# A change to a kernel

A Trainium2 kernel in raw Bass. Each change is traced through the code before it is run; then its result is given, and at the end why.

## The inputs

From the reference program:

~~~python
D_MODEL = 2048
BATCH = 1
SEQ = 256
DEPTH = 1
PLE_DIM = 256
MIX_WIDTH = D_MODEL
HG_KEY = 128
HG_VAL = 128
HG_WIDTH = MIX_WIDTH // 2
HG_HEADS = HG_WIDTH // HG_KEY
ATT_HEAD_DIM = 128
ATT_WIDTH = MIX_WIDTH - HG_WIDTH
ATT_HEADS = ATT_WIDTH // ATT_HEAD_DIM
DILATED_BRANCHES = ((128, 1), (512, 4), (2048, 16))
ATT_BLOCK = 128
CHUNK = 64
D_FF = 5632
CONV_WIDTH = 3
EPS = 1e-6
IN_SIZES = (HG_WIDTH, HG_WIDTH, HG_WIDTH, HG_WIDTH, ATT_WIDTH, ATT_WIDTH, ATT_WIDTH)
IN_COLS = sum(IN_SIZES)
MEM_LEN = 256
HEAD_DIM = 128
N_CONV_GROUPS = 4
CONV_W = N_CONV_GROUPS * HEAD_DIM
CONV_K = 31
N_FOX_HEADS = 8
FOX_W = N_FOX_HEADS * HEAD_DIM
N_MEM_HEADS = 4
MEM_W = N_MEM_HEADS * HEAD_DIM
MIX_W = CONV_W + FOX_W + MEM_W
Q_BLOCK = 128
FORGET_BIAS_INIT = 2.0
D_IN = 3 * CONV_W + 4 * FOX_W + N_FOX_HEADS + 2 * MEM_W
_drawn_inputs = setup_inputs
def setup_inputs(seed=0):
    out = dict(first_inputs(seed))
    for name, value in second_inputs(seed + 1).items():
        if name != "x":
            out[name + "_2"] = value
    return out
def setup_inputs(seed=0):
    import zlib
    import numpy as np
    out = dict(_drawn_inputs(seed))
    spreads = {}
    factors = {'conv_b': 3.489,
     'mem_2': 3.391,
     'norm_g_2': 4.972,
     'mem_norm_g_2': 8.0,
     'b_f_2': 64.0,
     'conv_b_2': 39.043,
     'conv_ln_g_2': 42.152,
     'conv_ln_b_2': 171.871,
     'w_mem_kv_2': 3.228}
    for name, (base, spread) in spreads.items():
        noise = np.random.default_rng([zlib.crc32(name.encode()), seed]).standard_normal(out[name].shape)
        drawn = base * np.exp(spread * noise) if base else spread * noise
        out[name] = __import__('jax').numpy.asarray(drawn.astype(out[name].dtype))
    for name, factor in factors.items():
        out[name] = (out[name] * factor).astype(out[name].dtype)
    return out
~~~

## The kernel

This version passes the check below. Parts that the changes do not touch are left out, as marked.

~~~python
from contextlib import ExitStack
import numpy as np
import concourse.bass as bass
from concourse import mybir
F32 = mybir.dt.float32
F32R = mybir.dt.float32r
BF16 = mybir.dt.bfloat16
U8 = mybir.dt.uint8
ALU = mybir.AluOpType
ACT = mybir.ActivationFunctionType
AX_X = mybir.AxisListType.X
P = 128
T = 256
D = 2048
KT = D // P
# ... lines 16 to 23 left out
NS = 4
# ... lines 25 to 35 left out
G_OUT, U_OUT = 60, 60
# ... lines 37 to 44 left out
G_MEM, U_MEM = 290, 232
G_CG, U_CG = 298, 240
G_PW = 302
G_OUT2, U_OUT2 = 303, 244
FOX_GROUP = 4
FOX_CELLS = FOX_GROUP * P
FOX_BLOCKS = 3
# ... lines 52 to 57 stand in the diff
    at = 0
    for name, n in (("lb", HEADS), ("hgrn_norm", HEADS), ("ln_mix_post", KT), ("ln_ffn_pre", KT),
                    ("conv", 4 * 2 * FT), ("ln_ffn_post", KT), ("norm_g_2", KT), ("mem_norm_g_2", KT),
                    ("taps", GROUPS * TAPS), ("conv_b_2", GROUPS), ("conv_ln_g", GROUPS), ("conv_ln_b", GROUPS),
                    ("final_g", KT)):
        V[name] = at
        at += n
# ... lines 65 to 79 left out
def build(nc, a, out):
    with ExitStack() as ctx:
        def sem(name):
            return ctx.enter_context(nc.semaphore(name))
# ... lines 84 to 113 left out
        cols = sb("cols", [P, 32])
        dummy = sb("dummy", [P, 8])
        x_col = dummy[:, 4:6]
# ... lines 117 to 119 left out
        mult = sb("mult", [P, 3 * P], BF16)
# ... lines 121 to 129 left out
        KB = 1024
# ... lines 131 to 134 left out
        xs_mix = big[:, 0:KT, :]
# ... lines 136 to 227 left out
        y_parts = (slice(0, 4), slice(4, 8), slice(8, 10), slice(10, 12), slice(12, 14), slice(14, 16))
        h4 = over("h4", a_at, 0, [P, TILES_OUT, T])
        token_sum = over("token_sum", a_at, 12 * KB, [P, TOKEN_CELLS])
        token_sq = over("token_sq", a_at, 14 * KB, [P, TOKEN_CELLS])
        o_out = over("o_out", a_at, 16 * KB, [P, 2, D])
        token_gain = over("token_gain", big_at, 80 * KB, [P, TOKEN_CELLS])
        token_rest = over("token_rest", big_at, 82 * KB, [P, TOKEN_CELLS])
        token_gained = over("token_gained", big_at, 84 * KB, [P, 2, TOKEN_CELLS])
        assert at[0] <= nc.sbuf_top, at[0] - nc.sbuf_top
        ps = ctx.enter_context(nc.psum_tensor("ps", [P, 2, 2 * T], F32))
        ps_lev = ctx.enter_context(nc.psum_tensor("ps_lev", [P, 2, 2, T], F32))
        ps_sc = ctx.enter_context(nc.psum_tensor("ps_sc", [P, 2 * T], F32))
        ps_t = ctx.enter_context(nc.psum_tensor("ps_t", [P, 2 * T], F32))
        bank_a = ctx.enter_context(nc.psum_tensor("bank_a", [P, 2 * T], F32))
        ps_a, ps_cross = bank_a[:, 0:T], bank_a[:, T:T + P]
        bank_b = ctx.enter_context(nc.psum_tensor("bank_b", [P, 2 * T], F32))
        ps_b = bank_b[:, 0:T]
# ... lines 245 to 253 stand in the diff
            if name not in S:
                S[name] = sem(name)
# ... lines 256 to 267 stand in the diff
            return s(kind), n
        steps = {name: (kind, n * count) for kind, count, names in (
            ("square_added", KT, ("mixed_acc", "y_acc", "h3_acc", "h4_acc")),
            ("gain_put", KT, ("mixed_gain", "y_gain", "h4_gain")),
            ("residual_made", QUARTERS, ("h1_made", "h2_made")),
            ("tile_high", KT, ("xs_mem_hi", "xs_u_hi")),
            ("quarter_squared", QUARTERS, ("x_squared", "h1_sq")),
        ) for n, name in enumerate(names)}
# ... lines 276 to 279 left out
        w_hi, w_lo, w_used = sem("w_hi"), sem("w_lo"), sem("w_used")
        part_made, small_ready, out_free = sem("part_made"), sem("small_ready"), sem("out_free")
# ... lines 282 to 285 left out
        def output_made(eng, g, o, last, before):
            eng.wait_ge(*((w_used, g + 1) if o == last else (part_made, before + o + 1)))
        block = ctx.enter_context(nc.Block())
        def x_part(c):
            return slice(KT + c * KT * T // QUARTERS if c else 0, KT + (c + 1) * KT * T // QUARTERS)
        def x_pair(n):
            return slice(KT + 2 * n * T if n else 0, KT + 2 * (n + 1) * T)
# ... lines 293 to 300 left out
        def split_of(k):
            return next(n for n, (k0, k1) in enumerate(SPLITS) if k0 <= k < k1)
        def landings(i, per, start, j):
            return i * (16 * per // NS) + 16 * ((start + j) // NS + 1)
        def by_tile(t, first, tile, m, inner=1):
            return bass.AP(t.tensor, t.offset + first, [t.ap[0], (tile, 2), (2 * m, P // (2 * m)), (inner, m)])
        def key_half(t, m):
            return by_tile(t, 0, P + m, m)
        def query_half(t, m, width=P):
# ... lines 310 to 315 stand in the diff
            return G_FOX + gr * FOX_GROUP * (1 + FOX_BLOCKS)
        def fox_block(i):
            return fox_values_block(i // FOX_GROUP) + FOX_GROUP + FOX_BLOCKS * (i % FOX_GROUP)
        def fox_output(i):
            return U_FOX + FOX_BLOCKS * i
        def column(name, i, n=1):
            return vec[:, bass.ds(V[name] + i, n)]
        @block.sync
        def _(sp):
            def load(g, source, slot):
                if not (isinstance(g, int) and g <= FIRST):
                    sp.wait_ge(w_used, g - (NS - 1))
                width = source.shape[-1]
                sp.dma_start(stage[:, slot, 0:width], source).then_inc(w_landed[slot], 16)
            def load_run(start, count, source):
                n = count // NS
                with sp.Fori(0, n) as i:
# ... lines 333 to 336 left out
            def constant(dst, name, done="consts_in"):
                full = tuple(slice(None) for _ in dst.shape)
                sp.dma_start(dst[full], a[name]).then_inc(s(done), 16)
            for n, (k0, k1) in enumerate(CHUNKS):
                sp.dma_start(three[:, k0:k1, :, :], a["w_three"][:, k0:k1, :, :]).then_inc(chunk_landed(n), 16)
            load(3, a["w_a"][3 - FIRST], 3)
            load(4, a["w_a"][4 - FIRST], 0)
            sp.dma_start(vec[:, :], a["vec"]).then_inc(s("consts_in"), 16)
# ... lines 345 to 351 left out
            load_run(2 * NS, G_OUT - 2 * NS, a["w_a"][2 * NS - FIRST:G_OUT - FIRST])
            load_run(G_OUT, NS, a["w_a"][G_OUT - FIRST:G_OUT + NS - FIRST])
            sp.wait_ge(s("mix_done"), HEADS)
            for c in range(2 * QUARTERS):
                load(G_OUT + NS + c, a["w_a"][G_OUT + NS + c - FIRST], (G_OUT + NS + c) % NS)
                if c >= QUARTERS:
                    part = x_part(c - QUARTERS)
                    sp.dma_start(x_in[:, part], a["xT"][:, part]).then_inc(s("later_in"), 16)
            load_run(G_OUT + 3 * NS, G_UP - G_OUT - 3 * NS, a["w_a"][G_OUT + 3 * NS - FIRST:G_UP - FIRST])
            load_run(G_UP, NS, a["w_a"][G_UP - FIRST:G_UP + NS - FIRST])
            sp.dma_start(mem_again[:, :, :], a["memT"]).then_inc(s("later_in"), 16)
            load_run(G_UP + NS, G_DOWN - G_UP - NS, a["w_a"][G_UP + NS - FIRST:G_DOWN - FIRST])
            load_run(G_DOWN, 4, a["w_down"][0:4])
            sp.wait_ge(w_used, G_DOWN)
            sp.dma_start(p_raw[:, :, :], a["pT"]).then_inc(s("side_in"), 16)
# ... lines 367 to 369 left out
            sp.wait_ge(w_hi, G_PG + 1)
            sp.dma_start(ahead[:, :], a["w_b"][G_AHEAD - G_PE]).then_inc(w_landed[G_AHEAD % NS], 16)
            load_run(G_AHEAD + 1, G_CONV + 3 - G_AHEAD, a["w_b"][G_AHEAD + 1 - G_PE:])
            sp.wait_ge(s("h3_ready"), KT)
            sp.dma_start(bias_fox, a["bias_fox"]).then_inc(s("fox_in"), 16)
            sp.dma_start(wfg[:, :, :], a["wfg"]).then_inc(s("fox_in"), 16)
            load_run(G_CONV + 4, G_FOX + 1 - G_CONV, a["w_b"][G_CONV + 4 - G_PE:])
            sp.wait_ge(*event("c_ready"))
            sp.dma_start(a["c_rows"], cc[:, :]).then_inc(s("fox_in"), 16)
            load(G_FOX + 5, a["w_b"][G_FOX + 5 - G_PE], (G_FOX + 5) % NS)
            sp.wait_ge(s("fox_in"), 3 * 16)
            sp.dma_start(c_wide[:, :, :], a["c_rows"].rearrange("(o h) t -> o h t", o=1).to_broadcast([P, HEADS, T])).then_inc(s("fox_in"), 16)
            load_run(G_FOX + 6, G_OUT2 + NS - G_FOX - 6, a["w_b"][G_FOX + 6 - G_PE:G_OUT2 + NS - G_PE])
            sp.dma_start(token_gain[:, :], a["g_tail"].to_broadcast([P, TOKEN_CELLS])).then_inc(s("side_in"), 16)
            load_run(G_OUT2 + NS, N_BLOCKS - G_OUT2 - NS, a["w_b"][G_OUT2 + NS - G_PE:])
            features = slice(0, TILES_OUT * P)
            sp.wait_ge(*event("out_0"))
# ... lines 387 to 400 stand in the diff
            chain = Chain(act, scalar_step)
            link = chain.link
            def ahead_hi():
                act.wait_ge(w_landed[G_AHEAD % NS], landings(0, NS, G_AHEAD, 0))
                act.wait_ge(w_used, G_AHEAD - NS + 1)
                act.activation(whi[:, G_AHEAD % NS, :], ahead[:, :], ACT.Copy).then_inc(w_hi, 1)
            def hi(start, i, per, j, cells=KT):
                slot = (start + j) % NS
                act.wait_ge(w_landed[slot], landings(i, per, start, j))
                act.activation(whi[:, slot, 0:cells * P], stage[:, slot, 0:cells * P], ACT.Copy).then_inc(w_hi, 1)
            def hi_in_halves(g):
                slot = g % NS
                act.wait_ge(w_landed[slot], landings(0, NS, g, 0))
                act.activation(whi[:, slot, 0:BW // 2], stage[:, slot, 0:BW // 2], ACT.Copy).then_inc(s("part_hi"), 1)
                act.activation(whi[:, slot, BW // 2:], stage[:, slot, BW // 2:], ACT.Copy).then_inc(w_hi, 1)
            def evac(u, b, ahead=0, bank=None, blocks=1):
                act.wait_ge(w_used, u + ahead + 1)
                act.wait_ge(out_free, u + 1)
                act.activation(small[:, b, :], (ps[:, b, :] if bank is None else bank)[:, T:2 * T], ACT.Copy).then_inc(small_ready, blocks)
            def inverse_root(t, waits, done, tables=True):
# ... lines 421 to 424 left out
                act.activation(t, t, ACT.Exp, scale=-0.5).then_inc(done, 1)
            def root_tables():
                act.preload_act_table_set("natural_log_exp_and_others")
            def norm(t, name, sums):
                act.wait_ge(*event(name + "_summed"))
                link(act.activation(t, sums, ACT.Ln, scale=1.0 / D, bias=eps[:, 0:1]))
                act.activation(t, t, ACT.Exp, scale=-0.5).then_inc(event(name + "_norm")[0], 1)
            def split_hi(dst, src, done, scale=1.0):
                act.activation(dst, src, ACT.Copy, scale=scale).then_inc(step(done, 0)[0] if done in steps else s(done), 1)
# ... lines 434 to 436 left out
            act.wait_ge(out_free, FIRST)
            act.activation(dummy[:, 1:2], dummy[:, 0:1], ACT.Copy).then_inc(small_ready, FIRST)
# ... lines 439 to 442 left out
            def x_tile_hi(c):
                await_x(act, c)
                act.activation(act_a[:, c, 0:T], h[:, c, :], ACT.Copy, scale=x_gain[:, c:c + 1]).then_inc(s("xs_x_hi"), 1)
            act.wait_ge(s("xg"), WHOLE)
            act.activation(act_a[:, quarter(0), 0:T], xg[:, :, :], ACT.Copy).then_inc(s("xs_x_hi"), 1)
            squared(0)
            for k0, k1 in SPLITS:
# ... lines 450 to 453 left out
                act.activation(three_hi[:, k0:k1, :, :], three[:, k0:k1, :, :], ACT.Copy).then_inc(s("part_hi"), 1)
# ... lines 455 to 457 left out
            act.activation(whi[:, 3, BW // 2:], stage[:, 3, BW // 2:], ACT.Copy).then_inc(s("part_hi"), 1)
            act.activation(whi[:, 3, 0:BW // 2], stage[:, 3, 0:BW // 2], ACT.Copy).then_inc(w_hi, FIRST + 1)
# ... lines 460 to 466 left out
            def attention_turned(n):
                wait(act, "p_turned", n + 1)
                act.activation(pT[:, :], ps_t[:, 0:3 * P], ACT.Copy).then_inc(s("pT_ready"), 1)
            def attention_out(n):
                wait(act, "att_out", n + 1)
                for half, order in ((slice(0, P), slice(0, P)), (slice(P, T), slice(T - 1, P - 1, -1))):
                    act.activation(xs_mix[:, bass.ds(HEADS + n, 1), half], ps_b[:, order].unsqueeze(1), ACT.Copy).then_inc(s("att_hi"), 1)
            def recurrence_out(n):
                wait(act, "o_done", 2 * n + 2)
                act.activation(xs_mix[:, bass.ds(n, 1), 0:T], osb[:, :].unsqueeze(1), ACT.Copy).then_inc(s("o_hi"), 1)
            def tanh(e, x, lin, done, i, scale=1.0):
                wait(act, lin, i + 1)
                act.activation(e[:, :], x[:, :], ACT.Tanh, scale=scale).then_inc(s(done), 1)
            def turned(dst, ready):
                act.wait_ge(s(ready), 1)
                act.activation(dst, ps_t[:, 0:T].rearrange("p (a b) -> p a b", a=2), ACT.Copy).then_inc(s("values_kept"), 1)
            def values_kept(i, u):
                act.wait_ge(w_used, u + 5 + 1)
                wait(act, "hg_out", i)
                wait(act, "att_out", i)
                for t in range(2):
                    act.activation(values[:, t, :, :], ps_t[:, t * T:(t + 1) * T].rearrange("p (a b) -> p a b", a=2), ACT.Copy,
                                   scale=x_col[:, t:t + 1]).then_inc(s("values_kept"), 1)
            def attention_exp(i):
                wait(act, "att_max", i + 1)
                act.activation(sm[:, 0:P], sm[:, 0:P], ACT.Exp, bias=cols[:, 2:3]).then_inc(s("att_exp"), 1)
                act.activation(sm[:, P:3 * P], sm[:, P:3 * P], ACT.Exp, bias=cols[:, 3:4]).then_inc(s("att_exp"), 1)
            def cross(i):
                wait(act, "lev_ready", i * 5 + 5)
                act.activation(sT[:, P:2 * P], ps_cross, ACT.Copy).then_inc(s("cross_ready"), 1)
# ... lines 497 to 500 left out
            def first_head():
# ... lines 502 to 512 left out
                act.activation(x_col[:, :], ps_t[:, T:2 * T:P], ACT.Copy).then_inc(event("x_col")[0], 1)
# ... lines 514 to 518 left out
            def second_head():
# ... lines 520 to 525 left out
                act.activation(ones_r[:, :], ones[:, :], ACT.Copy).then_inc(event("ones_rounded")[0], 1)
# ... lines 527 to 542 left out
                act.wait_ge(*event("x_col"))
# ... lines 544 to 718 left out
            def split_h3(k):
                act.wait_ge(s("h3_ready"), k + 1)
                act.activation(act_a[:, bass.ds(k, 1), 0:T], h[:, bass.ds(k, 1), :], ACT.Copy,
                               scale=column("norm_g_2", k)).then_inc(s("xs_n_hi"), 1)
            def gate_blocks(i, first=False):
                for j in range(4):
# ... lines 725 to 732 left out
                    act.wait_ge(out_free, U_PG + k + 3)
# ... lines 734 to 741 left out
            for n in range(GROUPS):
# ... lines 743 to 750 left out
                if n == GROUPS - 1:
                    root_tables()
                    act.wait_ge(*event("z_abs"))
                    act.activation(z1[:, :], z1[:, :], ACT.Exp, scale=-1.0).then_inc(event("z_exp")[0], 1)
                    act.wait_ge(*event("z_exp"))
                    act.activation(z1[:, :], z1[:, :], ACT.Ln, bias=1.0).then_inc(event("z_ln")[0], 1)
                act.wait_ge(s("cv_lin"), n + 1)
                act.activation(ce[:, :], cx[:, 1, :], ACT.Tanh, scale=0.5).then_inc(s("cv_sig"), 1)
                if n == 0:
                    hi(G_CONV, 0, 0, 4)
            def fox_turned(n):
                wait(act, "fp_turned", n + 1)
                act.activation(fpT[:, 0:3 * P], ps_t[:, 0:3 * P], ACT.Copy).then_inc(s("fpT_ready"), 1)
            def fox_out(n):
                wait(act, "fo_done", n + 1)
                act.activation(xs_y[:, bass.ds(GROUPS + n, 1), 0:T], fo[:, :].unsqueeze(1), ACT.Copy).then_inc(s("fo_hi"), 1)
# ... lines 767 to 773 left out
            def tap_products(i, j):
# ... lines 775 to 777 left out
                for k in range(GROUPS):
                    act.activation(made[:, k:k + 1, :], upad[:, k:k + 1, bass.ds(4 * i + j, T)], ACT.Copy,
                                   scale=tap_column(4 * i + j, k)).then_inc(s("product_made"), 1)
# ... lines 781 to 794 left out
            def fox_values_kept(gr):
                act.wait_ge(w_used, fox_values_block(gr) + FOX_GROUP)
                wait(act, "fo_ready", gr * FOX_GROUP)
                act.wait_ge(*event("rcol_ready"))
                for t in range(2):
                    act.activation(fvfour[:, t, :], wide_banks[t], ACT.Copy, scale=cols[:, 28 + t:29 + t]).then_inc(s("fvtok_ready"), 1)
            def fox_head(i, before=None):
# ... lines 802 to 817 left out
                act.activation(fge[:, :], fgx[:, :], ACT.Tanh, scale=0.5).then_inc(s("fg_tanh"), 1)
                wait(act, "fox_max", i + 1)
                act.activation(fs[:, 0:P], fs[:, 0:P], ACT.Exp, bias=cols[:, 10:11], accum_out=cols[:, 12:13]).then_inc(s("fox_exp"), 1)
                act.activation(fs[:, P:3 * P], fs[:, P:3 * P], ACT.Exp, bias=cols[:, 11:12], accum_out=cols[:, 13:14]).then_inc(s("fox_exp"), 1)
# ... lines 822 to 826 left out
            def memory_turned(n):
                act.wait_ge(s("mp_turned"), n + 1)
                act.activation(fpT[:, :], ps_t[:, :], ACT.Copy).then_inc(s("mpT_ready"), 1)
            def memory_out(n):
                act.wait_ge(s("mo_done"), n + 1)
                act.activation(xs_y[:, GROUPS + HEADS + n, 0:T], fo[:, :], ACT.Copy).then_inc(s("mo_hi"), 1)
            for n in range(MEM_HEADS):
# ... lines 834 to 843 left out
                for t in range(2):
                    act.activation(fs[:, t * T:t * T + T], ps_sc[:, t * T:t * T + T], ACT.Exp, bias=cols[:, 20 + t:21 + t],
                                   accum_out=cols[:, 22 + t:23 + t]).then_inc(s("mem_exp"), 1)
                act.wait_ge(s("mg_lin"), n + 1)
                act.activation(fge[:, :], fgx[:, :], ACT.Tanh, scale=0.5).then_inc(s("mg_tanh"), 1)
                act.wait_ge(s("mv_turned"), n + 1)
                act.activation(fvtok[:, :, :], ps_b.rearrange("p (a b) -> p a b", a=2), ACT.Copy).then_inc(s("mvtok_ready"), 1)
            act.wait_ge(s("cl_ready"), GROUPS)
            act.activation(usq[:, :, :], uc[:, :, :], ACT.Tanh, scale=0.5).then_inc(event("cl_sig")[0], 1)
            for k in range(GROUPS):
# ... lines 854 to 857 left out
                if k == 0:
                    act.wait_ge(*event("cs_ready"))
                    act.activation(xs_cv[:, :, 0:T], uc[:, :, :], ACT.Copy).then_inc(s("xs_cv_hi"), 1)
# ... lines 861 to 863 left out
                act.activation(usq[:, k, :], sg_c[:, k, :], ACT.Tanh, scale=0.5).then_inc(s("cg_sig"), 1)
# ... lines 865 to 874 left out
            act.wait_ge(*event("rest_turned"))
            act.activation(token_rest[:, :], bank_b[:, :], ACT.Copy).then_inc(event("rest_kept")[0], 1)
            def token_root_made(half, src):
                one = slice(half, half + 1)
                squares = act.activation(token_sq[:, :], src, ACT.Square, accum_out=cols[:, 2 + half:3 + half])
                if half:
                    squares.then_inc(event("squared_1")[0], 1)
                    act.wait_ge(*event("squared_1"))
                else:
                    link(squares)
                act.wait_ge(*event("base_ready"))
# ... lines 886 to 901 stand in the diff
            link = chain.link
            def lo(start, i, per, j, cells=KT):
                dve.wait_ge(w_hi, i * per + (start + j + 1))
                slot = (start + j) % NS
                part = slice(0, cells * P)
                dve.tensor_tensor(wlo[:, slot, part], stage[:, slot, part], whi[:, slot, part].bitcast(F32),
                                  ALU.subtract).then_inc(w_lo, 1)
            def ahead_lo():
                dve.wait_ge(w_hi, G_AHEAD + 1)
                dve.tensor_tensor(wlo[:, G_AHEAD % NS, :], ahead[:, :], whi[:, G_AHEAD % NS, :].bitcast(F32),
                                  ALU.subtract).then_inc(w_lo, 1)
            def lo_in_halves(g, parts_before):
# ... lines 914 to 917 left out
                dve.tensor_tensor(wlo[:, slot, BW // 2:], stage[:, slot, BW // 2:], whi[:, slot, BW // 2:].bitcast(F32),
                                  ALU.subtract).then_inc(w_lo, 1)
            def add(u, b, dst=None, bank=None, blocks=1):
                dve.wait_ge(small_ready, u + 1)
                dve.tensor_tensor(tmp[:, b, :] if dst is None else dst, (ps[:, b, :] if bank is None else bank)[:, 0:T], small[:, b, :],
                                  ALU.add).then_inc(out_free, blocks)
            def scaled(u, b, dst, done, by=None, factor=None):
                dve.wait_ge(out_free, u + 3)
# ... lines 926 to 931 left out
            def queries_scaled(u, b):
                dve.wait_ge(out_free, u + 3)
# ... lines 934 to 939 left out
            dve.memset(dummy[:, :], 0.0).then_inc(out_free, FIRST)
            dve.memset(warm[:, :], 0.0).then_inc(out_free, 2)
# ... lines 942 to 975 left out
            dve.tensor_tensor(wlo[:, 3, 0:BW // 2], stage[:, 3, 0:BW // 2], whi[:, 3, 0:BW // 2].bitcast(F32),
                              ALU.subtract).then_inc(w_lo, FIRST + 1)
# ... lines 978 to 986 left out
            middle, half, ex = cols[:, 16:24], cols[:, 24:32], cols[:, 8:16]
# ... lines 988 to 1009 left out
            def attention_split(n):
                wait(dve, "att_hi", 2 * n + 2)
                for half, order, low in ((slice(0, P), slice(0, P), slice(T, T + P)),
                                         (slice(P, T), slice(T - 1, P - 1, -1), slice(T + P, 2 * T))):
                    dve.tensor_tensor(xs_mix[:, bass.ds(HEADS + n, 1), low], ps_b[:, order].unsqueeze(1),
                                      xs_mix[:, bass.ds(HEADS + n, 1), half].bitcast(F32), ALU.subtract).then_inc(s("att_split"), 1)
# ... lines 1016 to 1020 left out
            def recurrence_split(n):
                wait(dve, "o_hi", n + 1)
                dve.tensor_tensor(xs_mix[:, bass.ds(n, 1), T:2 * T], osb[:, :].unsqueeze(1),
                                  xs_mix[:, bass.ds(n, 1), 0:T].bitcast(F32), ALU.subtract).then_inc(s("mix_done"), 1)
# ... lines 1025 to 1050 left out
            def attention_max(i):
# ... lines 1052 to 1056 left out
                dve.tensor_scalar(cols[:, 2:4], cols[:, 0:2], -1.0, None, ALU.mult).then_inc(s("att_max"), 1)
            def attention_weights(i):
# ... lines 1059 to 1063 left out
                dve.tensor_scalar(sm[:, 0:P], sm[:, 0:P], cols[:, 6:7], None, ALU.mult).then_inc(s("p_ready"), 1)
                dve.tensor_scalar(sm[:, P:3 * P], sm[:, P:3 * P], cols[:, 7:8], None, ALU.mult).then_inc(s("p_ready"), 1)
# ... lines 1066 to 1397 left out
            def forget_gate():
                dve.wait_ge(*event("z_ln"))
# ... lines 1400 to 1409 left out
            def fox_values(gr, before=None):
                for j in range(FOX_GROUP):
                    lo(fox_values_block(gr) + j + 3, 0, 0, 0)
                    if gr == 0 and j == 0:
                        dve.wait_ge(*event("rstd_turned"))
                        dve.tensor_copy(cols[:, 28:30], bank_b[:, 0:T:P]).then_inc(event("rcol_ready")[0], 1)
# ... lines 1416 to 1419 left out
            def fox_head(i, before=None):
# ... lines 1421 to 1439 left out
                dve.tensor_scalar(cols[:, 10:12], cols[:, 8:10], -1.0, None, ALU.mult).then_inc(s("fox_max"), 1)
# ... lines 1441 to 1443 left out
                dve.tensor_scalar(fs[:, 0:P], fs[:, 0:P], cols[:, 14:15], None, ALU.mult).then_inc(s("fp_ready"), 1)
                dve.tensor_scalar(fs[:, P:3 * P], fs[:, P:3 * P], cols[:, 15:16], None, ALU.mult).then_inc(s("fp_ready"), 1)
# ... lines 1446 to 1464 left out
            for n in range(MEM_HEADS):
                u = U_MEM + 2 * n
                if n == 3:
                    dve.wait_ge(*event("usq_summed"))
# ... lines 1469 to 1476 left out
                dve.tensor_scalar(cols[:, 20:22], cols[:, 18:20], -1.0, None, ALU.mult).then_inc(s("mem_max"), 1)
# ... lines 1478 to 1482 left out
                for t in range(2):
                    dve.tensor_scalar(fs[:, t * T:t * T + T], fs[:, t * T:t * T + T], cols[:, 24 + t:25 + t], None,
# ... lines 1485 to 1496 left out
            dve.wait_ge(*event("cl_sig"))
# ... lines 1498 to 1524 left out
            def out2(i, j, ahead):
# ... lines 1526 to 1529 left out
                dve.wait_ge(out_free, u + 3)
                k = 4 * i + j
                dve.tensor_tensor(h4[:, bass.ds(k, 1), :], tmp[:, j % 2:j % 2 + 1, :], h[:, bass.ds(k, 1), :],
# ... lines 1533 to 1537 left out
            dve.wait_ge(*event("rest_turned"))
            dve.tensor_scalar(cols[:, 0:2], ps_a[:, 0:2], 1.0 / D, EPS, ALU.mult, ALU.add).then_inc(event("base_ready")[0], 1)
            def first_tokens_scaled():
                dve.wait_ge(*event("spread_0"))
                n = TILES_OUT // OUT_PARTS
                by = ps_sc[:, 0:P].unsqueeze(1).to_broadcast([P, n, P])
                for c in range(OUT_PARTS):
                    made = o_out[:, 0, tail_part(c)].rearrange("p (k t) -> p k t", t=P)
# ... lines 1546 to 1554 stand in the diff
            dve.tensor_tensor(token_sum[:, :], wide_banks[0], token_rest[:, :], ALU.add).then_inc(event("token_summed")[0], 1)
            dve.wait_ge(*event("token_summed"))
            dve.tensor_tensor(token_gained[:, 0, :], token_sum[:, :], token_gain[:, :], ALU.mult).then_inc(event("gained_0")[0], 1)
            dve.wait_ge(*step("h4_gain", TILES_OUT))
            first_tokens_scaled()
            dve.wait_ge(*event("squared_1"))
            dve.tensor_tensor(token_gained[:, 1, :], wide_banks[1], token_gain[:, :], ALU.mult).then_inc(event("gained_1")[0], 1)
            last_tokens_scaled()
        @block.gpsimd
        def _(pool):
# ... lines 1565 to 1606 left out
            squares_and_gain(KT, lambda i: mixed[:, bass.ds(i, 1), :], sq1[:, :].unsqueeze(1),
                             lambda i: pool.wait_ge(out_free, U_OUT + i + 3), "mixed", "ln_mix_post")
            pool.wait_ge(*event("h1_norm"))
            def token_norm(i, first=False):
                for q in range(4):
                    n = 4 * i + q
                    pool.wait_ge(out_free, U_UP + n + 3)
# ... lines 1614 to 1636 left out
            squares_and_gain(KT - 1, lambda i: y[:, bass.ds(i, 1), :], sq2[:, :].unsqueeze(1),
                             lambda i: pool.wait_ge(out_free, U_DOWN + i + 3), "y", "ln_ffn_post")
# ... lines 1639 to 1644 left out
            def add_tap(i, j):
                made = (sg_c, usq)[j % 2]
                for half in range(2):
                    pair = slice(2 * half, 2 * half + 2)
                    pool.wait_ge(s("product_made"), i * 16 + 4 * j + 2 * half + 2)
                    if not (isinstance(i, int) and j == 1):
                        pool.wait_ge(s("product_added"), i * 8 + 2 * (j - 1) + half - 1)
# ... lines 1652 to 1673 left out
            squares_and_gain(TILES_OUT, lambda i: h4[:, bass.ds(i, 1), :], sq4[:, 0:1, :],
                             lambda i: pool.wait_ge(s("h4_ready"), i + 1), "h4", "final_g")
        @block.tensor
        def _(pe):
# ... lines 1678 to 1682 left out
            def cells(slot, bank, xs, order, opens=True, closes=True, ready=None):
                for n, c in enumerate(order):
                    if ready is not None:
                        ready(c)
                    ins = product(slot, c, xs[:, c, :], bank, opens and n == 0, closes and n == len(order) - 1)
                return ins
            def await_block(start, i, per, j, u):
                pe.wait_ge(w_lo, i * per + (start + j + 1))
                pe.wait_ge(out_free, u + 1)
            def whole(start, i, per, j, u, bank, xs, order=tuple(range(KT)), ready=None):
                await_block(start, i, per, j, u)
                cells((start + j) % NS, bank, xs, order, ready=ready).then_inc(w_used, 1)
# ... lines 1695 to 1699 left out
            def turn(dst, src, done, inc=1):
                ins = pe.transpose(dst, src, ident[:, :])
                if inc:
                    ins.then_inc(s(done), 1)
# ... lines 1704 to 1771 left out
            def token_values(start, i, n):
# ... lines 1773 to 1775 left out
                pe.wait_ge(w_lo, i * 8 + (start + 4 + n + 1))
                for c in range(KT // 2):
                    k, cell = n * KT // 2 + c, slice(c * T, (c + 1) * T)
                    for t in range(2):
                        half = ps_t[:, t * T:(t + 1) * T]
# ... lines 1781 to 1784 left out
                ins.then_inc(w_used, 1)
# ... lines 1786 to 1799 left out
            def attention_value_turned():
                pe.wait_ge(s("av_ready"), 1)
                pe.wait_ge(s("values_kept"), 1)
                pe.wait_ge(*event("x_col"))
# ... lines 1804 to 1810 left out
            def last_block(start, i, u, b):
# ... lines 1812 to 1814 left out
                cells((start + 6) % NS, b, act_a, range(7 * KT // 8, KT), opens=False).then_inc(w_used, 1)
            def first_head():
                u = U_MIX
                pe.wait_ge(out_free, FIRST + 2)
# ... lines 1819 to 1821 left out
                for k in range(KT):
# ... lines 1823 to 1835 left out
                    if k in freed:
                        ins.then_inc(w_used, 1)
# ... lines 1838 to 1843 left out
                cells(3, 1, act_a, (*range(WHOLE + 2, KT // 2), *range(WHOLE)), opens=False).then_inc(w_used, 1)
# ... lines 1845 to 1851 left out
            def second_head():
# ... lines 1853 to 1858 left out
                cells((start + 1) % NS, 0, act_a, range(KT // 4, KT), opens=False).then_inc(w_used, 1)
                attention_out(0)
                await_block(start, 1, 8, 2, u + 2)
                cells((start + 2) % NS, 1, act_a, range(6), closes=False)
                levels(0, range(4, LEVELS + 1))
                cells((start + 2) % NS, 1, act_a, range(6, KT), opens=False).then_inc(w_used, 1)
                await_block(start, 1, 8, 3, u + 3)
                cells((start + 3) % NS, 0, act_a, range(5), closes=False)
                recurrence_weighted(0)
                cells((start + 3) % NS, 0, act_a, range(5, KT), opens=False).then_inc(w_used, 1)
                token_values(start, 1, 0)
                pe.wait_ge(*event("ones_rounded"))
# ... lines 1871 to 1874 left out
                whole(start, 1, 8, 6, u + 6, 1, act_a)
                levels(1, range(4, LEVELS + 1))
            def mixers_head(i, before, memory=True, behind=0):
                start, u = G_MIX - 2 - behind, U_MIX + i * 8 - 2 - behind
                whole(start, i, 8, 0, u, behind, act_a)
                recurrence_weighted(before)
                attention_turned(before)
                whole(start, i, 8, 1, u + 1, 1 - behind, act_a)
                whole(start, i, 8, 2, u + 2, behind, act_a)
                whole(start, i, 8, 3, u + 3, 1 - behind, act_a)
# ... lines 1885 to 1890 left out
                if memory:
                    whole(start, i, 8, 6, u + 6, behind, act_a)
# ... lines 1893 to 1895 left out
                if memory:
                    pe.wait_ge(s("xs_mem"), KT)
                    whole(start, i, 8, 7, u + 7, 1 - behind, xs_mem)
# ... lines 1899 to 1904 left out
            late = (HEADS - 1, 2 * HEADS - 1)
            known = [c for c in range(KT) if c not in (*late, HEADS - 2)] + [HEADS - 2]
            first, half = 5, 11
            pe.wait_ge(s("mix_done"), HEADS - 2)
            pe.wait_ge(s("att_split"), 2 * HEADS - 2)
            await_block(G_OUT, 0, 0, 0, U_OUT)
            cells(G_OUT % NS, 0, xs_mix, known[:4], closes=False)
            recurrence_weighted(HEADS - 1)
            cells(G_OUT % NS, 0, xs_mix, known[4:], opens=False, closes=False,
                  ready=lambda c: c == HEADS - 2 and pe.wait_ge(s("mix_done"), HEADS - 1))
            await_block(G_OUT, 0, 0, 1, U_OUT + 1)
            cells((G_OUT + 1) % NS, 1, xs_mix, known[:first], closes=False)
            recurrence_summed(HEADS - 1)
            attention_turned(HEADS - 1)
            cells((G_OUT + 1) % NS, 1, xs_mix, known[first:half], opens=False, closes=False)
            attention_out(HEADS - 1)
            cells((G_OUT + 1) % NS, 1, xs_mix, known[half:], opens=False, closes=False)
            pe.wait_ge(w_lo, G_OUT + 3)
# ... lines 1923 to 1932 stand in the diff
            await_block(G_FILL, 0, 0, 0, U_FILL)
            cells(G_FILL % NS, 0, xs_mem, range(KT // 2), closes=False)
            column_sums(ps_a, [acc[:, :]], lambda n: step("mixed_acc", KT), "mixed_summed")
            cells(G_FILL % NS, 0, xs_mem, range(KT // 2, KT), opens=False).then_inc(w_used, 1)
            for j in range(1, 4):
                whole(G_FILL, 0, 0, j, U_FILL + j, j % 2, xs_mem)
            for part in (slice(0, KT // 2), quarter(2), quarter(3)):
                for j, bank in enumerate(wide_banks):
                    if part.start == 0:
                        pe.wait_ge(w_lo, G_UP + j + 1)
                    ins = cells((G_UP + j) % NS, bank, act_a, range(KT)[part], opens=part.start == 0, closes=part.stop == KT,
                                ready=None if j else lambda c: pe.wait_ge(s("xs_u"), c + 1))
                    if part.stop == KT:
                        ins.then_inc(w_used, 1)
            pe.wait_ge(w_lo, G_UP + 3)
            pe.wait_ge(out_free, U_UP + 1)
            cells((G_UP + 2) % NS, 0, act_a, range(KT)).then_inc(w_used, 1)
            pe.wait_ge(w_lo, G_UP + 4)
            pe.wait_ge(out_free, U_UP + 2)
            cells((G_UP + 3) % NS, 1, act_a, range(KT // 4), closes=False)
            column_sums(ps_b, [acc[:, :]], lambda n: event("h1_halved"), "h1_summed")
            cells((G_UP + 3) % NS, 1, act_a, range(KT // 4, KT), opens=False).then_inc(w_used, 1)
            with pe.Fori(0, FT // 2 - 1) as i:
                for j in range(4):
                    whole(G_UP + 4, i, 4, j, U_UP + 4 + 4 * i + j, j % 2, act_a)
            column_sums(ps_sc[:, 0:T], [acc[:, :]], lambda n: event("mem_sum"), "mem_summed")
            with pe.Fori(0, KT // 2) as i:
                for j in range(8):
                    part, bank = j % 4, j // 4
                    pe.wait_ge(w_lo, G_DOWN + 8 * i + j + 1)
                    if part == 0:
                        pe.wait_ge(out_free, U_DOWN + 2 * i + bank + 1)
# ... lines 1965 to 1969 left out
                    ins.then_inc(w_used, 1)
# ... lines 1971 to 1973 left out
            def parts(g, outs, last, per, xs, pairs_from=None):
                pe.wait_ge(w_lo, g + 1)
                for o in outs:
                    if pairs_from is None:
                        place = whole_outputs[o]
                    else:
# ... lines 1980 to 1982 left out
                        if pair >= len(pair_banks) - 2:
                            pe.wait_ge(out_free, U_PG + 2)
                        place = pair_place(pairs_from + o)
                    for c in range(per):
                        cell = slice((o * per + c) * P, (o * per + c + 1) * P)
# ... lines 1988 to 1991 left out
                    ins.then_inc(w_used if o == last else part_made, 1)
# ... lines 1993 to 1997 left out
            for part in (slice(0, KT // 2), *y_parts[2:]):
                opens = part.start == 0
                for j in range(3):
                    if opens:
                        pe.wait_ge(s("pe_kept"), (2, 3, 4)[j])
                        pe.wait_ge(w_lo, G_PG + j + 1)
# ... lines 2004 to 2007 left out
                    if part.stop == KT:
                        ins.then_inc(w_used, 1)
            pe.wait_ge(w_lo, G_PG + 4)
            pe.wait_ge(out_free, U_PG + 3)
            cells((G_PG + 3) % NS, gate_banks[3], xs_h, range(KT)).then_inc(w_used, 1)
# ... lines 2013 to 2015 left out
            late = KT - 2
# ... lines 2017 to 2020 left out
            for j in range(2):
                cells((G_CONV + j) % NS, j, act_a, range(late, KT), opens=False,
                      ready=None if j else lambda c: pe.wait_ge(s("xs_n"), c + 1)).then_inc(w_used, 1)
            column_sums(ps_b, [acc[:, :]], lambda n: step("h3_acc", KT), "h3_summed")
            for j in range(2, 2 * GROUPS):
# ... lines 2026 to 2032 left out
                if j == 2 * GROUPS - 2:
                    pe.wait_ge(*event("fl_added"))
                    pe.matmul(ps_t[0:HEADS, 0:T], row_parts[:, :], fs[:, 0:T], start=True, stop=True).then_inc(event("fl_ready")[0], 1)
# ... lines 2036 to 2043 left out
            def fox_values(gr, before=None):
                for j in range(FOX_GROUP):
                    g = fox_values_block(gr) + j
                    pe.wait_ge(w_lo, g + 1)
# ... lines 2048 to 2055 left out
                    ins.then_inc(w_used, 1)
# ... lines 2057 to 2094 left out
            for n in range(MEM_HEADS):
# ... lines 2096 to 2100 left out
                else:
                    await_block(G_MEM, 0, 0, 1, u + 1)
                    cells((G_MEM + 1) % NS, 1, act_a, range(KT // 2), closes=False)
                    fox_turned(HEADS - 1)
                    cells((G_MEM + 1) % NS, 1, act_a, range(KT // 2, KT), opens=False).then_inc(w_used, 1)
# ... lines 2106 to 2110 left out
                turn(ps_b[:, 0:P], mkv[:, MEM_HEADS + n, 0:P], None, 0)
                turn(ps_b[:, P:T], mkv[:, MEM_HEADS + n, P:T], "mv_turned")
                if n == 0:
                    column_sums(ps_lev[:, 0, 0, :], [sg_c[:, 2, :]], lambda n: event("uc_sum"), "uc_summed")
                if n == 2:
                    column_sums(ps_lev[:, 1, 0, :], [usq[:, 0, :]], lambda n: event("usq_sum"), "usq_summed")
            for k in range(GROUPS):
                whole(G_CG, 0, 0, k, U_CG + k, k % 2, act_a)
# ... lines 2119 to 2127 left out
            with pe.Fori(0, 3) as i:
                for j in range(4):
                    whole(G_OUT2, i, 4, j, U_OUT2 + 4 * i + j, j % 2, xs_y, order,
                          ready=None if j else lambda c: c == 0 and pe.wait_ge(s("xs_yc"), GROUPS))
            def tokens(j, half, last=False, part=range(KT // 4)):
                slot = (G_OUT2 + TILES_OUT + j) % NS
                pe.wait_ge(w_lo, G_OUT2 + TILES_OUT + j + 1)
                for c in part:
                    k = j * (KT // 4) + c
                    cell = slice(c * TOKEN_CELLS, (c + 1) * TOKEN_CELLS)
                    x_hi, x_lo = xs_y[:, k, half * P:(half + 1) * P], xs_y[:, k, T + half * P:T + (half + 1) * P]
                    pe.matmul(wide_banks[half], x_hi, whi[:, slot, cell], start=k == 0, stop=False)
                    pe.matmul(wide_banks[half], x_hi, wlo[:, slot, cell], start=False, stop=False)
                    ins = pe.matmul(wide_banks[half], x_lo, whi[:, slot, cell], start=False, stop=k == KT - 1)
                if last:
                    ins.then_inc(event(f"tokens_{half}")[0], 1)
            def root_spread():
                pe.wait_ge(*event("root_0"))
                pe.matmul(ps_sc[:, 0:P], cols[:, 6:7].to_broadcast([P, P]), ident[:, :], start=True, stop=True).then_inc(event("spread_0")[0], 1)
# ... lines 2147 to 2149 left out
            pe.wait_ge(*step("h4_acc", TILES_OUT))
            for half in range(2):
                pe.matmul(ps_a[:, half:half + 1], acc[:, half * P:(half + 1) * P], ones[:, 0:1], start=True, stop=True)
            for n in range(KT - TILES_OUT):
                pe.matmul(wide_banks[1][:, n * P:(n + 1) * P], h[:, TILES_OUT + n, P:T], ident[:, :], start=False, stop=False)
            for n in range(KT - TILES_OUT - 1):
                turn(bank_b[:, n * P:(n + 1) * P], h[:, TILES_OUT + n, 0:P], None, 0)
            turn(bank_b[:, 3 * P:], h[:, KT - 1, 0:P], "summed")
            tokens(2, 0)
            tokens(3, 0, last=True)
            tokens(1, 1)
            tokens(2, 1, part=range(2))
            root_spread()
            tokens(2, 1, part=range(2, 4))
# ... lines 2164 to 2173 stand in the diff
    f32, b16 = np.float32, mybir.dt.np(BF16)
    get = {n: np.asarray(x) for n, x in inputs.items()}
    def features(x):
        return np.ascontiguousarray(x.T.reshape(-1, P, x.shape[0]).transpose(1, 0, 2))
    def vector(x):
        return x.reshape(-1, P).T
    def blocks(w):
# ... lines 2181 to 2207 left out
    last = get["w_out_2"][0][:, TILES_OUT * P:].reshape(4, KT // 4, P, TOKEN_CELLS).transpose(0, 2, 1, 3).reshape(4, P, BW)
    w_b = np.concatenate([w_pe, blocks(get["w_pg"][0]), conv, fox, mem, blocks(cv_g), pw, blocks(get["w_out_2"][0][:, :TILES_OUT * P]), last])
# ... lines 2210 to 2254 left out
~~~

## The check

Each version is built for the chip and then run in the instruction-level simulator with its race detector on. The run must end, and the outputs must be finite and agree with the reference within bounds. A version can fail by a data race, a semaphore race, a deadlock, NaN or inf, wrong values, a read of memory that it has not written, or a refusal by the build. The simulator fills memory that was never written with NaN and refuses most reads of bytes that still belong to an earlier tile.

## Change 1, to the kernel above

~~~diff
--- before.py
+++ after.py
@@ -52,6 +52,7 @@
 TILES_OUT = KT - 4
 TOKEN_CELLS = (KT - TILES_OUT) * P
 OUT_PARTS = 3
+TAIL = (2, 0, 1, 3)
 N_BLOCKS = 319
 V = {}
 def _vector_columns():
@@ -245,9 +246,9 @@
         wide_banks = [ps_lev[:, b, :, :].rearrange("p a b -> p (a b)") for b in range(2)]
         first_outputs = [ps_lev[:, 0, 0, :], ps_lev[:, 1, 0, :], ps_b]
         gate_banks = [wide_banks[1], ps_sc[:, :], ps_t[:, :], wide_banks[1]]
-        out_banks = [ps[:, 0, :], ps[:, 1, :], wide_banks[0], ps[:, 1, :]]
+        out_banks = [ps[:, 0, :], ps[:, 1, :], *wide_banks]
         whole_outputs = [ps_lev[:, 0, 0, :], ps_lev[:, 1, 0, :], ps_sc[:, 0:T], ps_t[:, 0:T]]
-        tail_banks = [ps[:, 0, :], ps[:, 1, :], ps_t[:, :]]
+        tail_banks = [ps[:, 0, :], ps[:, 1, :], ps_t[:, :], bank_b[:, :]]
         pair_banks = [*wide_banks, ps_sc[:, :], ps_t[:, :], bank_b[:, :], ps[:, 0, :], ps[:, 1, :]]
         S = {}
         def s(name):
@@ -256,12 +257,12 @@
             return S[name]
         once = {name: (kind, n + 1) for kind, names in (
             ("summed", ("x_summed", "x_turned", "mixed_summed", "h1_summed", "mem_summed", "y_summed", "h3_summed", "fl_parts", "fl_ready", "rstd_turned", "uc_summed",
-                        "usq_summed", "rest_turned", "tokens_0", "spread_0", "tokens_1", "part_turned_2", "part_turned_0", "part_turned_1")),
+                        "usq_summed", "rest_turned", "tokens_0", "spread_0", "tokens_1", "groups_turned", "last_group_turned")),
             ("mean_square", ("uc_ms",)),
             ("normed", ("x_norm", "mixed_norm", "h1_norm", "mem_norm", "y_norm", "h3_norm", "uc_norm")),
             ("squares_added", ("mem_sum", "uc_sum", "usq_sum")),
             ("vector_made", ("x_halved", "h1_halved", "wfg_ready", "fl_added", "z_abs", "c_ready", "rcol_ready", "usq_ready", "cs_ready", "base_ready", "token_summed", "gained_0", "gained_1")),
-            ("scalar_made", ("x_col", "ones_rounded", "z_exp", "z_ln", "cl_sig", "rest_kept", "root_0", "out_0", "squared_1", "root_1", "part_out_2", "out_1")),
+            ("scalar_made", ("x_col", "ones_rounded", "z_exp", "z_ln", "cl_sig", "rest_kept", "root_0", "out_0", "squared_1", "root_1", "half_out_0", "half_out_1", "half_out_2", "half_out_3")),
         ) for n, name in enumerate(names)}
         def event(name):
             kind, n = once[name]
@@ -310,6 +311,10 @@
             return by_tile(t, m, width - m, m)
         def tail_part(c):
             return slice(c * TILES_OUT * P // OUT_PARTS, (c + 1) * TILES_OUT * P // OUT_PARTS)
+        def tail_half(c, m):
+            return slice((2 * c + m) * T, (2 * c + m + 1) * T)
+        def tail_turned(n, m):
+            return tail_banks[2 * (n // 2) + m][:, n % 2 * T:(n % 2 + 1) * T]
         def quarter(c):
             return slice(c * KT // QUARTERS, (c + 1) * KT // QUARTERS)
         def fox_values_block(gr):
@@ -387,14 +392,10 @@
             sp.dma_start(out[0][:, TILES_OUT * P:], o_out[:, 0, TILES_OUT * P:]).then_inc(s("out_done"), 16)
             sp.wait_ge(s("o_ready"), OUT_PARTS)
             sp.dma_start(out[0][:, features], o_out[:, 0, features]).then_inc(s("out_done"), 16)
-            sp.wait_ge(*event("part_out_2"))
-            sp.dma_start(out[1][:, tail_part(2)], o_out[:, 1, tail_part(2)]).then_inc(s("out_done"), 16)
-            sp.wait_ge(s("o_ready"), OUT_PARTS + 1)
-            sp.dma_start(out[1][:, tail_part(0)], o_out[:, 1, tail_part(0)]).then_inc(s("out_done"), 16)
-            sp.wait_ge(*event("out_1"))
-            sp.dma_start(out[1][:, TILES_OUT * P:], o_out[:, 1, TILES_OUT * P:]).then_inc(s("out_done"), 16)
-            sp.wait_ge(s("o_ready"), OUT_PARTS + 2)
-            sp.dma_start(out[1][:, tail_part(1)], o_out[:, 1, tail_part(1)]).then_inc(s("out_done"), 16)
+            for n, c in enumerate(TAIL):
+                sp.wait_ge(s("o_ready"), OUT_PARTS + n + 1)
+                sp.wait_ge(*event(f"half_out_{n}"))
+                sp.dma_start(out[1][:, tail_part(c)], o_out[:, 1, tail_part(c)]).then_inc(s("out_done"), 16)
             sp.wait_ge(s("out_done"), (3 + OUT_PARTS) * 16)
         @block.scalar
         def _(act):
@@ -886,16 +887,20 @@
                 link(act.activation(cols[:, 4 + half:5 + half], cols[:, 2 + half:3 + half], ACT.Ln, scale=1.0 / D, bias=cols[:, one]))
                 act.activation(cols[:, 6 + half:7 + half], cols[:, 4 + half:5 + half], ACT.Exp, scale=-0.5).then_inc(event(f"root_{half}")[0], 1)
                 act.wait_ge(*event(f"root_{half}"))
-                if half:
-                    act.wait_ge(*event("part_turned_2"))
-                    act.activation(o_out[:, 1, tail_part(2)], tail_banks[2], ACT.Copy, scale=cols[:, 7:8]).then_inc(event("part_out_2")[0], 1)
-                act.wait_ge(*event(f"gained_{half}"))
-                act.activation(o_out[:, half, TILES_OUT * P:], token_gained[:, half, :], ACT.Copy,
-                               scale=cols[:, 6 + half:7 + half]).then_inc(event(f"out_{half}")[0], 1)
             act.wait_ge(*event("token_summed"))
             token_root_made(0, token_sum[:, :])
+            act.wait_ge(*event("gained_0"))
+            act.activation(o_out[:, 0, TILES_OUT * P:], token_gained[:, 0, :], ACT.Copy, scale=cols[:, 6:7]).then_inc(event("out_0")[0], 1)
             act.wait_ge(*event("tokens_1"))
             token_root_made(1, wide_banks[1])
+            for n, c in enumerate(TAIL):
+                if n < OUT_PARTS:
+                    act.wait_ge(*event("last_group_turned" if n == 2 else "groups_turned"))
+                    half = tail_turned(n, 1)
+                else:
+                    act.wait_ge(*event("gained_1"))
+                    half = token_gained[:, 1, T:2 * T]
+                act.activation(o_out[:, 1, tail_half(c, 1)], half, ACT.Copy, scale=cols[:, 7:8]).then_inc(event(f"half_out_{n}")[0], 1)
         @block.vector
         def _(dve):
             chain = Chain(dve, vector_step)
@@ -1546,9 +1551,11 @@
                     dve.tensor_tensor(made, h4[:, c * n:(c + 1) * n, 0:P], by, ALU.mult).then_inc(s("o_ready"), 1)
             def last_tokens_scaled():
                 dve.wait_ge(*event("root_1"))
-                for c in range(OUT_PARTS - 1):
-                    dve.wait_ge(*event(f"part_turned_{c}"))
-                    dve.tensor_scalar(o_out[:, 1, tail_part(c)], tail_banks[c], cols[:, 7:8], None, ALU.mult).then_inc(s("o_ready"), 1)
+                for n, c in enumerate(TAIL):
+                    if n < OUT_PARTS:
+                        dve.wait_ge(*event("last_group_turned" if n == 2 else "groups_turned"))
+                    half = tail_turned(n, 0) if n < OUT_PARTS else token_gained[:, 1, 0:T]
+                    dve.tensor_scalar(o_out[:, 1, tail_half(c, 0)], half, cols[:, 7:8], None, ALU.mult).then_inc(s("o_ready"), 1)
             dve.wait_ge(s("side_in"), 2 * 16)
             dve.wait_ge(*event("rest_kept"))
             dve.wait_ge(*event("tokens_0"))
@@ -1923,10 +1930,13 @@
             cells((G_OUT + 2) % NS, out_banks[2], xs_mix, known[:4], closes=False)
             pe.wait_ge(s("att_split"), 2 * HEADS)
             pe.wait_ge(s("mix_done"), HEADS)
-            for j in range(2):
+            cells(G_OUT % NS, out_banks[0], xs_mix, late, opens=False).then_inc(w_used, 1)
+            cells((G_OUT + 2) % NS, out_banks[2], xs_mix, known[4:], opens=False, closes=False)
+            for j in range(1, 3):
                 cells((G_OUT + j) % NS, out_banks[j], xs_mix, late, opens=False).then_inc(w_used, 1)
-            cells((G_OUT + 2) % NS, out_banks[2], xs_mix, (*known[4:], *late), opens=False).then_inc(w_used, 1)
-            whole(G_OUT, 0, 0, 3, U_OUT + 3, out_banks[3], xs_mix)
+            pe.wait_ge(w_lo, G_OUT + 4)
+            pe.wait_ge(out_free, U_OUT + 3)
+            cells((G_OUT + 3) % NS, out_banks[3], xs_mix, range(KT)).then_inc(w_used, 1)
             with pe.Fori(0, 3) as i:
                 for j in range(4):
                     whole(G_OUT + 4, i, 4, j, U_OUT + 4 + 4 * i + j, j % 2, xs_mix)
@@ -2164,10 +2174,10 @@
             tokens(3, 1, last=True)
             pe.wait_ge(*step("h4_gain", TILES_OUT))
             n = TILES_OUT // OUT_PARTS
-            for c in (2, 0, 1):
-                for k in range(n - 1):
-                    turn(tail_banks[c][:, k * P:(k + 1) * P], h4[:, c * n + k, P:T], None, 0)
-                turn(tail_banks[c][:, (n - 1) * P:], h4[:, c * n + n - 1, P:T], "summed")
+            pe.wait_ge(*event("rest_kept"))
+            for m, c in enumerate(TAIL[:OUT_PARTS]):
+                for k in range(n):
+                    turn(tail_turned(m, k // 2)[:, k % 2 * P:(k % 2 + 1) * P], h4[:, c * n + k, P:T], "summed", m and k == n - 1)
 def kernel(**inputs):
     import concourse.bacc as bacc
     from concourse.bass_utils import run_bass_kernel_spmd
~~~

### Trace

1. Hunks in order.
 - Constants: `TAIL = (2, 0, 1, 3)`.
 - Banks: `out_banks[3]` moves from `ps[:, 1, :]` to `wide_banks[1]`; `tail_banks` gains `bank_b`.
 - Events: `summed` ends in `groups_turned`, `last_group_turned`; `scalar_made` ends in `half_out_0` to `half_out_3`.
 - Helpers: `tail_half` (columns of `o_out`) and `tail_turned` (halves of PSUM banks).
 - SP: row 1 leaves in four DMAs, each behind `o_ready` and `half_out_n`.
 - ACT: `out_0` leaves `token_root_made`; four half copies into `o_out[:, 1]`.
 - DVE: four half scalings, the last reading `token_gained[:, 1, 0:T]`.
 - PE, block 2 of the output product: order changed; block 3 is opened by hand with `out_free` at `U_OUT + 3`.
 - PE, tail: wait on `rest_kept`, twelve transposes, two increments.

2. Do the columns cover row 1? `tail_half(c, m)` starts at (2c+m)*256. c=2 gives 1024 and 1280, c=0 gives 0 and 256, c=1 gives 512 and 768, c=3 gives 1536 and 1792. `tail_part(3)` is 1536:2048. The eight halves tile 2048 columns once, and each DMA matches its two halves.

3. Do the transposes land where they are read? With n=4:
 - m=0, c=2: k=0,1 go to `ps[:, 0]` at 0 and 128; k=2,3 to `ps[:, 1]` at 0 and 128.
 - m=1, c=0: the same banks at 256 and 384.
 - m=2, c=1: index 2*(2//2) is 2, so `ps_t` at 0 and 128, then `bank_b` at 0 and 128.

 DVE reads `tail_turned(n, 0)` and ACT reads `tail_turned(n, 1)`: h4 tiles c*4, c*4+1 and c*4+2, c*4+3. These match the column halves.

4. Are the increments right? The last argument, `m and k == n - 1`, is 0 for all of m=0, and True at k=3 of m=1 and m=2. `turn` increments by 1 `if inc`. So `groups_turned` comes after the eighth transpose and `last_group_turned` after the twelfth, following `tokens_1` as listed. MATMULs complete in program order per the Trainium skill's TensorE page, so the first eight are complete at `groups_turned`.

5. Bank collisions in the tail? At n=0,1 DVE reads `ps[:, 0]` and ACT `ps[:, 1]`, two banks. PE may meanwhile write `ps_t` and `bank_b`, two others. At n=2 the reads follow `last_group_turned`. The ACT read of `bank_b` into `token_rest` is ended by the new `pe.wait_ge(*event("rest_kept"))`. ACT's square of `wide_banks[1]` against DVE's product is held apart by `squared_1`. No collision here.

6. ACT's count order: `root_0`, `out_0`, `squared_1`, `root_1`, then the four halves. The code increments in exactly that order. ACT's own read of `cols[:, 7:8]` follows the `root_1` wait. Its read of `token_gained[:, 1, T:2 * T]` follows `gained_1`.

7. SP counts: `o_ready` is 3 after row 0, then the waits are 4, 5, 6, 7, with DVE adding one per half. Six output DMAs make 96, and the final wait is (3+3)*16 = 96. It adds up.

8. The output product. Block 0 finishes its `late` cells, slot 2 takes `known[4:]` without closing, then blocks 1 and 2 take `late`. Each bank opens once and closes once, and `w_used` rises in block order. Block 3 waits for `out_free >= 63`. By the `add`/`scaled` convention, u+3 means output u was added, so output 60 is done. That needs only `w_used >= 61`, already given by block 0, so no cycle. The old value, 64, protected `ps[:, 1]`, which block 3 no longer uses. `wide_banks[1]` previously held the recurrence levels; `mix_done` at HEADS precedes. Whether the ACT and DVE evacuations of block 3 name `out_banks[3]` lies in left-out lines, and nothing is concluded from them.

9. Next block in the Fori: u=64 on bank 0 waits for 65, so output 62 is added; u=65 on bank 1 waits for 66, so output 63 is added. Both `ps` banks are free by then.

10. Each DVE read in `last_tokens_scaled`, by its writer. `cols[:, 7:8]` is ACT's, behind `root_1`. The PSUM halves are PE's, behind the two turned events. At n=3 the operand is `token_gained[:, 1, 0:T]`. Its writer is DVE: `dve.tensor_tensor(token_gained[:, 1, :], wide_banks[1], token_gain[:, :], ALU.mult).then_inc(event("gained_1")[0], 1)`. The loop waits only `if n < OUT_PARTS`, so n=3 has no wait. Does any earlier wait imply `gained_1`?
 - `root_1` comes from ACT, whose chain there is `tokens_1`, `squared_1`, `base_ready`. In the printed lines `squared_1` precedes the DVE product and does not follow it.
 - `groups_turned` and `last_group_turned` come from PE, behind `h4_gain` and `rest_kept`, both without `gained_1`.
 - `gained_1` is awaited by ACT at its n=3, but no result of that returns to DVE.

 So no semaphore path orders this write before this read.

11. Does program order close it? The Trainium skill's VectorE page says DRAIN does not make a same-engine read-after-write safe and that a wait is needed, although one intervening DVE op removed the stale read when measured. Three `tensor_scalar` instructions lie between here, so silicon would probably read right. The check, however, is a race detector. The kernel waits on its own increments even at a distance: `act.wait_ge(*event("x_col"))` in the second head for an ACT write in the first; Pool's `product_added` wait reaching back past the adjacent add. Before the change, only ACT read `token_gained[:, 1]`, behind `gained_1`. The new DVE read lacks the counterpart.

12. Operands: `tensor_scalar` from PSUM or SBUF with a [P, 1] pointer is legal for DVE, ACT copies to SBUF are legal, and all start at partition 0. Nothing there is refused.

13. Weighing. Banks, columns and counts hold in the printed lines. The remaining fault is the unordered DVE write and read of `token_gained[:, 1, 0:T]`, present on every schedule. The forecast is a reported data race on that buffer; the doubt is whether the detector accepts the three instructions between as order.

Verdict before the run: it fails with a data race (chance of passing: 30 in 100).

### Result

The version failed with a data race.

~~~text
RaceCondition: Single-core race (core 0)
READ(token_gained_153) without proper synchronization with prior op WRITE(token_gained_153) which is DVE instruction #1537, but this READ is only synchronized with DVE instructions through #1533.
Prior Instruction I-4892 : DVE TensorTensor wait:S[scalar_made]>=9 out=[dt.float32@token_gained_153_set+512:[[1024, 128], [1, 512]]] in=[dt.float32@ps_lev_set+512:[[1024, 128], [1, 512]], dt.float32@token_gain_151_set:[[512, 128], [1, 512]]] op=AluOpType.mult  update:S[vector_made]++1
Current Instruction I-4900 : DVE TensorScalarPtr out=[dt.float32@o_out_150_set+3584:[[4096, 128], [1, 256]]] in=[dt.float32@token_gained_153_set+512:[[1024, 128], [1, 256]], dt.float32@cols_65_set+7:[[32, 128], [1, 1]]] op0=AluOpType.mult reverse0=False op1=AluOpType.bypass reverse1=False apply_transpose=False is_tensor_scalar_addr=False is_scalar_tensor_tensor=False is_tensor_tensor_scan=False negate_second_output=False  update:S[o_ready]++1
~~~

## Trying a fix

Step 10 found this fault. The writer is DVE instruction #1537, the product into `token_gained[:, 1, :]`, and the reader is I-4900, the n=3 `tensor_scalar`, synchronized with DVE only through #1533. The repair tried supplies a DVE wait for `gained_1` before that read, as ACT has.

~~~diff
--- before.py
+++ after.py
@@ -1555,4 +1555,6 @@
                     if n < OUT_PARTS:
                         dve.wait_ge(*event("last_group_turned" if n == 2 else "groups_turned"))
+                    else:
+                        dve.wait_ge(*event("gained_1"))
                     half = tail_turned(n, 0) if n < OUT_PARTS else token_gained[:, 1, 0:T]
                     dve.tensor_scalar(o_out[:, 1, tail_half(c, 0)], half, cols[:, 7:8], None, ALU.mult).then_inc(s("o_ready"), 1)
~~~

The wait names the increment that the product itself makes, so the read of `token_gained[:, 1, 0:T]` is ordered after its write. That increment stands earlier in the same DVE stream, so the wait cannot deadlock, and no count changes. The remaining risk is a second fault that the first one hid: the evacuation of block 3 from `wide_banks[1]` rests on left-out lines, though the race was reported only near the end of the kernel. Chance of passing: 88 in 100.

The patched version passed the check.

The run confirms that the wait on `gained_1` cures the fault and that the rest of the change passes with it; the patched version was not run on a chip. The DVE half now has the wait that ACT's half already had, no printed line shows another place to mend, and no part of the change is given up. The try's remark on block 3 rests on left-out lines, as it says.

## Why change 1 failed

The deciding rule is the message's: a read must be synchronized with its writer, also on one engine. Before the change only ACT read this row, behind `act.wait_ge(*event(f"gained_{half}"))`. The Trainium skill's VectorE page agrees that DRAIN does not make such a read safe, but one intervening DVE op removed the stale read when measured; with three here, harm on a chip is unlikely but not settled.

The trace in hindsight. The forecast was right, and step 10 decided it. Step 11 carried it from hardware behaviour to the detector's rule, and step 13's doubt, whether the three instructions between would count as order, is settled: they do not. Step 8 left the evacuation of block 3 to left-out lines, and step 9 relied on the `out_free` convention, only partly printed; the patched version keeps both parts of the change and passes, so the check raised nothing there.

To carry over. When work moves to another engine, check that a wait or an explicit drain orders each operand's new reader after the writer's completion, a wait through the writer's own increment or one ordered after it, even when the writer is earlier on the same VectorE queue and other instructions lie between.
